# A change to a kernel

A Trainium2 kernel in Tile for eight cores. Each change is traced through the code before it is run; then its result is given, and at the end why.

## The inputs

From the reference program:

~~~python
D_MODEL = 1024
BATCH = 1
SEQ = 512
DEPTH = 1
HEAD_DIM = 128
HEADS_PER_GROUP = 4
DILATED_GROUPS = ((128, 1), (512, 4), (2048, 16))
N_GROUPS = 3
N_ATTN_HEADS = N_GROUPS * HEADS_PER_GROUP
ATTN_QKV_WIDTH = N_ATTN_HEADS * HEAD_DIM
ATTN_OUT_WIDTH = HEADS_PER_GROUP * HEAD_DIM
BAND_BLOCK = 128
LRU_WIDTH = D_MODEL
LRU_HEADS = 4
LRU_HEAD_DIM = LRU_WIDTH // LRU_HEADS
CONV_WIDTH = 4
LRU_C = 8.0
D_FF = 2816
REL_BUCKETS = 32
REL_MAX_DISTANCE = 2048
NORM_EPS = 1e-6
N_BRANCHES = 2
W_IN_COLS = 3 * ATTN_QKV_WIDTH + 2 * LRU_WIDTH + N_BRANCHES * D_MODEL
kernel_name = "hybrid_dilated_attn_rglru_macaron"
_drawn_inputs = setup_float32
def setup_float32(seed: int = 0) -> dict:
    key = jax.random.key(0)
    ks = jax.random.split(key, 32)
    f32 = jnp.float32
    def w(k, shape, fan_in):
        return jax.random.normal(k, shape, f32) * (fan_in ** -0.5)
    def gain(k):
        return 1.0 + 0.05 * jax.random.normal(k, (DEPTH, D_MODEL), f32)
    a0 = jax.random.uniform(ks[20], (DEPTH, LRU_WIDTH), f32, 0.9, 0.999)
    s = a0 ** (1.0 / LRU_C)
    a_param = jnp.log(s) - jnp.log1p(-s)
    return {
        "x": jax.random.normal(ks[0], (BATCH, SEQ, D_MODEL), f32),
        "ffn1_norm_pre": gain(ks[1]),
        "ffn1_norm_post": gain(ks[2]),
        "ffn1_w_gate": w(ks[3], (DEPTH, D_MODEL, D_FF), D_MODEL),
        "ffn1_w_up": w(ks[4], (DEPTH, D_MODEL, D_FF), D_MODEL),
        "ffn1_w_down": w(ks[5], (DEPTH, D_FF, D_MODEL), D_FF),
        "mix_norm_pre": gain(ks[6]),
        "mix_norm_post": gain(ks[7]),
        "w_in": w(ks[8], (DEPTH, D_MODEL, W_IN_COLS), D_MODEL),
        "rel_bias_table": 0.2 * jax.random.normal(ks[9], (REL_BUCKETS, N_ATTN_HEADS), f32),
        "conv_w": w(ks[10], (DEPTH, CONV_WIDTH, LRU_WIDTH), CONV_WIDTH),
        "conv_b": 0.02 * jax.random.normal(ks[11], (DEPTH, LRU_WIDTH), f32),
        "lru_w_x": w(ks[12], (DEPTH, LRU_HEADS, LRU_HEAD_DIM, LRU_HEAD_DIM), LRU_HEAD_DIM),
        "lru_b_x": 0.02 * jax.random.normal(ks[13], (DEPTH, LRU_HEADS, LRU_HEAD_DIM), f32),
        "lru_w_a": w(ks[14], (DEPTH, LRU_HEADS, LRU_HEAD_DIM, LRU_HEAD_DIM), LRU_HEAD_DIM),
        "lru_b_a": 0.02 * jax.random.normal(ks[15], (DEPTH, LRU_HEADS, LRU_HEAD_DIM), f32),
        "lru_a_param": a_param,
        "w_attn_branch": w(ks[16], (DEPTH, ATTN_OUT_WIDTH, D_MODEL), ATTN_OUT_WIDTH),
        "w_rec_branch": w(ks[17], (DEPTH, LRU_WIDTH, D_MODEL), LRU_WIDTH),
        "w_out": w(ks[18], (DEPTH, D_MODEL, D_MODEL), D_MODEL),
        "ffn2_norm_pre": gain(ks[21]),
        "ffn2_norm_post": gain(ks[22]),
        "ffn2_w_gate": w(ks[23], (DEPTH, D_MODEL, D_FF), D_MODEL),
        "ffn2_w_up": w(ks[24], (DEPTH, D_MODEL, D_FF), D_MODEL),
        "ffn2_w_down": w(ks[25], (DEPTH, D_FF, D_MODEL), D_FF),
    }
def setup_float32(seed=0):
    import zlib
    import numpy as np
    out = dict(_drawn_inputs(seed))
    spreads = {}
    factors = {'lru_b_x': 8.0, 'lru_b_a': 8.0, 'ffn2_norm_post': 3.566}
    for name, (base, spread) in spreads.items():
        noise = np.random.default_rng([zlib.crc32(name.encode()), seed]).standard_normal(out[name].shape)
        drawn = base * np.exp(spread * noise) if base else spread * noise
        out[name] = __import__('jax').numpy.asarray(drawn.astype(out[name].dtype))
    for name, factor in factors.items():
        out[name] = (out[name] * factor).astype(out[name].dtype)
    return out
def setup_inputs():
    return {k: jnp.asarray(v).astype(jnp.bfloat16) for k, v in setup_float32(0).items()}
~~~

## The kernel

This version passes the check below. Parts that the changes do not touch are left out, as marked.

~~~python
import math
import numpy as np
import ml_dtypes
import concourse.bass as bass
from concourse import mybir
BF = mybir.dt.bfloat16
F32 = mybir.dt.float32
AF = mybir.ActivationFunctionType
ALU = mybir.AluOpType
AX = mybir.AxisListType
G8 = [list(range(8))]
ALL = ("core_a", "core_b", "hbm")
D = 1024
KT = 8
T = 256
NCH = 2
FF = 352
FT = [(0, 128), (128, 128), (256, 96)]
EPS = 1e-6
MASK = -1.0e30
DEPTH = 3
WARM = 26
FILL = 0.7
L0N = 640
L1N = 384
LN = L0N + 2 * L1N
# ... lines 27 to 45 left out
def _bucket(dist):
    dist = np.asarray(dist)
    nf = np.maximum(dist, 1).astype(np.float64)
    large = 16 + np.floor(np.log(nf / 16) / math.log(2048 / 16) * 16 + 1e-9).astype(np.int64)
    large = np.minimum(large, 31)
    return np.where(dist < 16, dist, large)
def _onehot():
    e = np.zeros((33, LN + 1), np.float32)
    for i in range(L0N + 1):
        d = 385 - i
        e[int(_bucket(d)) if 0 <= d <= 128 else 32, i] = 1.0
    for g, step in ((1, 2), (2, 8)):
        dil = 4 if g == 1 else 16
        for i in range(L1N):
            n = 256 - i
            ok = n >= 0 and n % step == 0 and n // step <= 128
            e[int(_bucket(n // step * dil)) if ok else 32, 1 + L0N + (g - 1) * L1N + i] = 1.0
    return e.astype(ml_dtypes.bfloat16)
def kernel(tc, ins, outs):
    nc = tc.nc
    out = outs[0]
    PE, ACT, DVE, POOL, SP = nc.tensor, nc.scalar, nc.vector, nc.gpsimd, nc.sync
# ... lines 68 to 78 left out
    scratch = nc.dram_tensor("bias_lines", [128, LN], BF)
    pid = SP.partition_id()
    par = SP.snap(pid % 2)
    opp = SP.snap(1 - par)
    hd = SP.snap(pid // 2)
    vpid = DVE.partition_id()
    vpar = DVE.snap(vpid % 2)
    def dram(ap2, offset, dims):
        return bass.AP(ap2, offset, dims)
    from contextlib import ExitStack
    with ExitStack() as es:
        W = es.enter_context(tc.sbuf_pool(name="weights", bufs=1))
        A = es.enter_context(tc.sbuf_pool(name="acts", bufs=1))
        K = es.enter_context(tc.sbuf_pool(name="work", bufs=2))
        PSA = es.enter_context(tc.psum_pool(name="psa", bufs=3))
        PSF = es.enter_context(tc.psum_pool(name="psf", bufs=1))
        PSB = es.enter_context(tc.psum_pool(name="psb", bufs=1))
        PSX = es.enter_context(tc.psum_pool(name="psx", bufs=2))
        def psa(shape, dt=F32, name="psa_t"):
            return PSA.tile(shape, dt, name=name, tag="a")
        def psx(shape, dt=F32, name="psx_t"):
            return PSX.tile(shape, dt, name=name, tag="x")
        x = ins["x"]
        xt = [A.tile([128, D], BF, name=f"xt{i}") for i in range(4)]
        for i in range(2):
            SP.dma_start(out=xt[i][:], in_=x[0, i * 128:(i + 1) * 128, :])
        ident = W.tile([128, 128], BF, name="ident")
        ACT.dma_start(out=ident[:], in_=c_ident[:, :])
        g1b = W.tile([128, KT], BF, name="g1b")
        ACT.dma_start(out=g1b[:], in_=ins["ffn1_norm_pre"][0, :].rearrange("(k p) -> p k", p=128), allow_slow_non_contiguous=True)
        g1T = W.tile([128, KT], F32, name="g1T")
        warm = W.tile([128, 256], BF, name="warm")
        recent = []
        hold = []
        def bulk(dst, src):
            d = SP.dma_start(out=dst, in_=src)
            for m in hold:
                tc.add_manual_dep(d.ins, m.ins.name, mybir.DependencyInfo(mybir.DependencyClass.Sync, mybir.DependencyReason.DATA), reason="leaves the queue to the exchanges")
            hold.clear()
            if len(recent) >= DEPTH:
                tc.add_manual_dep(d.ins, recent[-DEPTH].ins.name, mybir.DependencyInfo(mybir.DependencyClass.Sync, mybir.DependencyReason.DATA), reason="bounded load queue")
            recent.append(d)
        def load_ffn(n):
            wg = W.tile([128, KT, FF], BF, name=f"wg{n}", tag="wg")
            wu = W.tile([128, KT, FF], BF, name=f"wu{n}", tag="wu")
            wd = W.tile([128, 3, D], BF, name=f"wd{n}", tag="wd")
# ... lines 125 to 135 left out
        GN = ("ffn1_norm_post", "mix_norm_pre", "mix_norm_post", "ffn2_norm_pre", "ffn2_norm_post")
        mmat = W.tile([128, 128], F32, name="mmat")
        gin = W.tile([4, 5, 256], BF, name="gin")
        selt = W.tile([4, 128], BF, name="selt")
        lwx = W.tile([128, 2, 128], BF, name="lwx")
        lwa = W.tile([128, 2, 128], BF, name="lwa")
        cw = W.tile([128, 2, 4], BF, name="cw")
        cb = W.tile([128, 2], BF, name="cb")
        lv = W.tile([128, 3], BF, name="lv")
        def small_m():
            POOL.dma_start(out=mmat[:], in_=c_m[:, :])
            POOL.dma_start(out=selt[:], in_=c_sel[:, :])
            for i, n in enumerate(GN):
                POOL.dma_start(out=gin[:, i, :], in_=ins[n][0, :].rearrange("(q c) -> q c", q=4))
        def small_l():
            POOL.dma_start(out=lwx[:], in_=ins["lru_w_x"][0, 0, :, :].rearrange("(o p) f -> p o f", p=128))
            POOL.dma_start(out=lwa[:], in_=ins["lru_w_a"][0, 0, :, :].rearrange("(o p) f -> p o f", p=128))
            for o in range(2):
                POOL.dma_start(out=cw[:, o, :], in_=ins["conv_w"][0, :, o * 128:(o + 1) * 128].rearrange("j p -> p j"), allow_slow_non_contiguous=True)
            POOL.dma_start(out=cb[:], in_=ins["conv_b"][0, :].rearrange("(o p) -> p o", p=128), allow_slow_non_contiguous=True)
            POOL.dma_start(out=lv[:, 0:1], in_=ins["lru_b_x"][0, :, :].rearrange("o p -> p o"), allow_slow_non_contiguous=True)
            POOL.dma_start(out=lv[:, 1:2], in_=ins["lru_b_a"][0, :, :].rearrange("o p -> p o"), allow_slow_non_contiguous=True)
            POOL.dma_start(out=lv[:, 2:3], in_=ins["lru_a_param"][:, :].rearrange("o p -> p o"), allow_slow_non_contiguous=True)
        oh = W.tile([33, LN], BF, name="oh")
        SP.dma_start(out=oh[:, 0:L0N], in_=c_oh[:, bass.ds(opp, L0N)])
        SP.dma_start(out=oh[:, L0N:LN], in_=c_oh[:, L0N + 1:LN + 1])
        tab = W.tile([33, 3], BF, name="tab")
        DVE.memset(tab[:], MASK)
        for g in range(3):
            SP.dma_start(out=tab[0:32, g:g + 1], in_=ins["rel_bias_table"][:, bass.ds(hd + g * 4, 1)], allow_slow_non_contiguous=True)
        xrow = []
        for c in range(NCH):
            t = A.tile([128, 256], BF, name=f"xrow{c}")
            SP.dma_start(out=t[:], in_=x[0, bass.ds(pid * 32 + c * T, 32), :].rearrange("a (q c) -> (a q) c", q=4))
            xrow.append(t)
        w_in = ins["w_in"]
        wq = W.tile([128, KT, 3, 128], BF, name="wq")
        wk = W.tile([128, KT, 3, 128], BF, name="wk")
        wv = W.tile([128, KT, 3, 128], BF, name="wv")
        wl = W.tile([128, KT, 5, 128], BF, name="wl")
        def load_col(dst, off, n=128):
            src = w_in[0, :, bass.ds(off, n)].rearrange("(k p) f -> p k f", p=128)
            for lo in range(0, KT, 4):
                bulk(dst[:, lo:lo + 4], src[:, lo:lo + 4])
        load_col(wl[:, :, 0:2, :].rearrange("p k o f -> p k (o f)"), hd * 256 + 4608, 256)
        for g in range(3):
            load_col(wq[:, :, g, :], hd * 128 + g * 512)
            load_col(wk[:, :, g, :], hd * 128 + (1536 + g * 512))
        for g in range(3):
            load_col(wv[:, :, g, :], hd * 128 + (3072 + g * 512))
        load_col(wl[:, :, 2, :], pid * 128 + 5632)
        load_col(wl[:, :, 3, :], pid * 128 + 6656)
        load_col(wl[:, :, 4, :], pid * 128 + 7680)
        waT = W.tile([128, 4, 128], BF, name="waT")
        wrT = W.tile([128, KT, 128], BF, name="wrT")
        wo = W.tile([128, D], BF, name="wo")
        steps = {}
        def step(name, prio, cost, deps, fn):
            steps[name] = (prio, cost, deps, fn)
        def emit_all():
            done, t = {}, 0.0
            left = dict(steps)
            while left:
                best, soon = None, None
                for n, (prio, cost, deps, fn) in left.items():
                    if any(d not in done for d in deps):
                        continue
                    ready = max([done[d] + lat for d, lat in deps.items()], default=0.0)
                    if ready <= t:
                        if best is None or prio < left[best][0]:
                            best = n
                    elif soon is None or ready < soon:
                        soon = ready
                if best is None:
                    assert soon is not None, list(left)
                    n = int((soon - t) * FILL / 0.13)
                    fill = PSB.tile([128, 1024], F32, name="fill", tag="s") if n else None
# ... lines 213 to 220 left out
        mhalf = W.tile([128, 1], F32, name="mhalf")
        def rstd_of(ms_ap, eps, name, scale=1.0):
            v = K.tile([128, 1], F32, name="v_" + name, tag="rs_v", bufs=4)
            DVE.tensor_scalar(out=v[:], in0=ms_ap, scalar1=scale, scalar2=eps, op0=ALU.mult, op1=ALU.add)
            r = K.tile([128, 1], F32, name="r_" + name, tag="rs_r" + name, bufs=1)
            POOL.tensor_tensor(out=r[:], in0=v[:], in1=mhalf[:], op=ALU.pow)
            return r
        def eng_copy(i, o, a):
            if i % 2 == 0:
                return DVE.tensor_copy(out=o, in_=a)
            return ACT.copy(out=o, in_=a)
        bias = W.tile([128, 896], BF, name="bias")
        dg = W.tile([128, 2, 4, 128], BF, name="dg")
        sm = W.tile([128, 12], F32, name="sm")
        cwf = W.tile([128, 8], F32, name="cwf")
        xrs = A.tile([128, 2, 3 + 512], BF, name="xrs")
        hs = A.tile([128, 512], F32, name="hs")
        kT0 = A.tile([128, 512], BF, name="kT0")
        kT12 = A.tile([128, 2, 256], BF, name="kT12")
        v0 = A.tile([128, 4, 128], BF, name="v0")
        v12 = A.tile([128, 2, 256], BF, name="v12")
        line = K.tile([128, LN], BF, name="line", tag="line", bufs=1)
        def s_warm():
            DVE.memset(warm[:], 0.0)
            POOL.memset(mhalf[:], -0.5)
            pw = psa([128, 512], name="pw")
            for _ in range(WARM):
                PE.matmul(out=pw[:, 0:256], lhsT=warm[:, 0:128], rhs=warm[:], start=True, stop=True)
        def s_gains(i):
            for n in GN[i:i + 1]:
                pgn = psx([128, 256], name="pgn")
                PE.matmul(out=pgn[:], lhsT=selt[:], rhs=gin[:, i, :], start=True, stop=True)
                t = W.tile([128, 256], BF, name="gr_" + n)
                ACT.activation(out=t[:], in_=pgn[:], func=AF.Copy, scale=0.5 if n.startswith("ffn") and n.endswith("post") else 1.0)
                gr[n] = t
        def s_lines(k):
            lo, n, g = ((0, 512, 0), (512, 128, 0), (L0N, L1N, 1), (L0N + L1N, L1N, 2))[k]
            pl = psx([128, 512], name="pl")
            PE.matmul(out=pl[:, 0:n], lhsT=tab[:, g:g + 1].to_broadcast([33, 128]), rhs=oh[:, lo:lo + n], start=True, stop=True)
            ACT.copy(out=line[:, lo:lo + n], in_=pl[:, 0:n])
            if k == 3:
                POOL.dma_start(out=scratch[:, :], in_=line[:])
        def s_bias():
            sc = scratch[:, :]
            POOL.dma_start(out=bias[:, 0:384], in_=bass.AP(sc.tensor, 256, [[LN - 2, 128], [1, 384]]))
            for g in range(2):
                POOL.dma_start(out=bias[:, 384 + g * 256:640 + g * 256], in_=bass.AP(sc.tensor, L0N + g * L1N + 128, [[LN - 1, 128], [1, 256]]))
        def s_taps():
            POOL.tensor_copy(out=cwf[:], in_=cw[:].rearrange("p o j -> p (o j)"))
            for o in range(2):
                for j in range(4):
                    POOL.tensor_scalar(out=dg[:, o, j, :], in0=ident[:], scalar1=cwf[:, o * 4 + j:o * 4 + j + 1], scalar2=None, op0=ALU.mult)
            POOL.memset(xrs[:, :, 0:3], 0.0)
        def s_lruc1():
            DVE.tensor_copy(out=sm[:, 0:2], in_=cb[:])
            DVE.tensor_scalar(out=sm[:, 2:4], in0=lv[:, 0:2], scalar1=0.5, scalar2=None, op0=ALU.mult)
            DVE.tensor_copy(out=sm[:, 6:7], in_=lv[:, 2:3])
            DVE.tensor_scalar(out=sm[:, 7:8], in0=sm[:, 6:7], scalar1=-1.0, scalar2=0.0, op0=ALU.mult, op1=ALU.max)
            ACT.activation(out=sm[:, 8:9], in_=sm[:, 6:7], func=AF.Abs)
            ACT.activation(out=sm[:, 9:10], in_=sm[:, 8:9], func=AF.Exp, scale=-1.0)
            DVE.tensor_scalar(out=sm[:, 10:11], in0=sm[:, 9:10], scalar1=1.0, scalar2=None, op0=ALU.add)
            ACT.activation(out=sm[:, 11:12], in_=sm[:, 10:11], func=AF.Ln)
        def s_lruc2():
            ACT.activation(out=sm[:, 6:7], in_=sm[:, 7:8], func=AF.Tanh)
            DVE.tensor_scalar(out=sm[:, 10:11], in0=sm[:, 10:11], scalar1=-1.0, scalar2=None, op0=ALU.add)
            DVE.tensor_tensor(out=sm[:, 9:10], in0=sm[:, 9:10], in1=sm[:, 10:11], op=ALU.subtract)
            DVE.tensor_tensor(out=sm[:, 9:10], in0=sm[:, 9:10], in1=sm[:, 11:12], op=ALU.add)
            DVE.tensor_tensor(out=sm[:, 9:10], in0=sm[:, 9:10], in1=sm[:, 7:8], op=ALU.add)
            DVE.tensor_scalar(out=sm[:, 4:5], in0=sm[:, 9:10], scalar1=-4.0, scalar2=None, op0=ALU.mult)
            DVE.tensor_scalar(out=sm[:, 5:6], in0=sm[:, 9:10], scalar1=4.0, scalar2=None, op0=ALU.mult)
            DVE.tensor_scalar(out=sm[:, 11:12], in0=sm[:, 9:10], scalar1=-8.0, scalar2=None, op0=ALU.mult)
        class C:
            pass
        cs = []
        for c in range(NCH):
            z = C()
            z.c, z.h = c, xrow[c]
            cs.append(z)
        def open_collective(z, bufs):
            with tc.collective(replica_groups=G8, shared_outs=[b[:] for b in bufs], sems=len(bufs), stream=f"c{z.c}") as cc:
                cc.wait_entry_barrier(synchronizes=[b[:] for b in bufs])
            z.cc, z.sem = cc, dict(zip([id(b) for b in bufs], cc.sems))
        def s_norm0a(z):
            z.u1 = A.tile([128, KT, T], BF, name=f"u1_{z.c}", tag=f"uu{z.c}")
            xs = xt[2 * z.c:2 * z.c + 2]
            ss = [K.tile([128, 1], F32, name="ss0", tag="ss", bufs=4) for t in range(2)]
            junk = [K.tile([128, D], BF, name="junk", tag="junk", bufs=2) for t in range(2)]
            ACT.activation(out=junk[0][:], in_=xs[0][:], func=AF.Square, accum_out=ss[0][:])
            DVE.tensor_tensor_reduce(out=junk[1][:], in0=xs[1][:], in1=xs[1][:], scale=1.0, scalar=0.0, op0=ALU.mult, op1=ALU.add, accum_out=ss[1][:])
            if z.c == 0:
                DVE.tensor_copy(out=g1T[:], in_=g1b[:])
            r = [rstd_of(ss[t][:], EPS, f"x{t}", scale=1.0 / D) for t in range(2)]
            z.xn = []
            for t in range(2):
                xn = K.tile([128, D], BF, name="xn", tag="xn", bufs=2)
                DVE.tensor_scalar(out=xn[:], in0=xs[t][:], scalar1=r[t][:], scalar2=None, op0=ALU.mult)
                z.xn.append(xn)
        def s_norm0b(z, t):
            ut, xn = z.u1, z.xn[t]
            pt = psx([128, KT, 128], BF, name="pt0")
            for k in range(KT):
                PE.transpose(out=pt[:, k, :], in_=xn[:, k * 128:(k + 1) * 128], identity=ident[:])
            DVE.tensor_tensor(out=ut[:, 0:5, t * 128:(t + 1) * 128], in0=pt[:, 0:5, :], in1=g1b[:, 0:5].unsqueeze(2).to_broadcast([128, 5, 128]), op=ALU.mult)
            for k in range(5, KT):
                ACT.activation(out=ut[:, k, t * 128:(t + 1) * 128], in_=pt[:, k, :], func=AF.Copy, scale=g1T[:, k:k + 1])
        def s_up(z, w, rhs, j, part):
            wg, wu, wd = w()
            if j == 0 and part == 0:
                z.ht = K.tile([128, 3, T], BF, name="ht", tag=f"ht{z.c}", bufs=1)
            o, m = FT[j]
            if part == 0:
                z.pg = psa([128, 2, T], name="pg")
            pg = z.pg
            i, ww = part, (wg, wu)[part]
            for k in range(KT):
                PE.matmul(out=pg[0:m, i, :], lhsT=ww[:, k, o:o + m], rhs=rhs(k), start=(k == 0), stop=(k == KT - 1))
            if part == 0:
                return
            th = K.tile([128, T], F32, name="th", tag="th")
            ACT.activation(out=th[0:m, :], in_=pg[0:m, 0, :], func=AF.Tanh, scale=0.5)
            v = K.tile([128, T], F32, name="sv", tag="sv")
            DVE.scalar_tensor_tensor(out=v[0:m, :], in0=th[0:m, :], scalar=1.0, in1=pg[0:m, 0, :], op0=ALU.add, op1=ALU.mult)
            DVE.tensor_tensor(out=z.ht[0:m, j, :].rearrange("p (t s a) -> p s t a", s=8, t=2), in0=v[0:m, :].rearrange("p (s t a) -> p s t a", s=8, t=2),
                              in1=pg[0:m, 1, :].rearrange("p (s t a) -> p s t a", s=8, t=2), op=ALU.mult)
        def send_rows(z, t):
            z.inc += z.cc.remote_dma_broadcast_einops(
                z.recv[t * 64:(t + 1) * 64, :, :], z.part[:, t, :], remote_sem=z.sem[id(z.recv)],
                rearrange="R (S a) (q c) -> S (a q) R c", sizes={"c": 256, "a": 16})
            if t == 1:
                z.cc.wait_inc(z.sem[id(z.recv)], z.inc, acquire=[z.recv[:]])
        def s_down(z, w, t):
            wg, wu, wd = w()
            if t == 0:
                z.part = K.tile([128, 2, D], BF, name="part", tag=f"part{z.c}", bufs=1)
                z.inc = 0
            for n in range(2):
                pd = psa([128, 512], name="pd")
                for j, (o, m) in enumerate(FT):
                    PE.matmul(out=pd[:], lhsT=z.ht[0:m, j, t * 128:(t + 1) * 128], rhs=wd[0:m, j, n * 512:(n + 1) * 512], start=(j == 0), stop=(j == 2))
                eng_copy(n, z.part[:, t, n * 512:(n + 1) * 512], pd[:])
            send_rows(z, t)
        def row_sq(z, src):
            junk = K.tile([128, 256], BF, name="junk2", tag="junk2", bufs=1)
            z.ss = K.tile([128, 1], F32, name="ss1", tag=f"ss{z.c}", bufs=2)
            ACT.activation(out=junk[:], in_=src, func=AF.Square, accum_out=z.ss[:])
        def row_rstd(z, eps):
            pm = psx([128, 1], name="pm")
            PE.matmul(out=pm[:], lhsT=mmat[:], rhs=z.ss[:], start=True, stop=True)
            return rstd_of(pm[:], eps, f"n{z.c}")
        def s_fold(z):
            z.pf = PSF.tile([128, 256], F32, name="pf", tag="pf")
            for r in range(8):
                PE.matmul(out=z.pf[:], lhsT=ident[:], rhs=z.recv[:, r, :], start=(r == 0), stop=(r == 7))
            row_sq(z, z.pf[:])
        def s_post(z, gpost, last):
            z.r1 = row_rstd(z, 4 * EPS)
        def s_post2(z, gpost, last):
            r1 = z.r1
            tmp = K.tile([128, 256], F32, name="ptmp", tag="ptmp", bufs=1)
            DVE.scalar_tensor_tensor(out=tmp[:], in0=z.pf[:], scalar=r1[:], in1=gr[gpost][:], op0=ALU.mult, op1=ALU.mult)
            if last:
                z.ob = K.tile([128, 256], BF, name="ob", tag=f"ob{z.c}", bufs=1)
# ... lines 383 to 387 left out
            h = A.tile([128, 256], F32, name="h", tag=f"h{z.c}", bufs=2)
# ... lines 389 to 391 left out
        def s_pre(z, gpre):
            z.r2 = row_rstd(z, EPS)
        def s_pre2(z, gpre):
            r2 = z.r2
            z.urow = K.tile([128, 256], BF, name="urow", tag=f"urow{z.c}", bufs=1)
            DVE.scalar_tensor_tensor(out=z.urow[:], in0=z.h[:], scalar=r2[:], in1=gr[gpre][:], op0=ALU.mult, op1=ALU.mult)
        def s_gather(z):
            pt = psx([128, 2, 128], BF, name="ptu")
            own = K.tile([128, 4, 2, 32], BF, name="uown", tag=f"uown{z.c}", bufs=1)
            for c2 in range(2):
                PE.transpose(out=pt[:, c2, :], in_=z.urow[:, c2 * 128:(c2 + 1) * 128], identity=ident[:])
            for c2 in range(2):
                z.marker = eng_copy(c2, own[:, :, c2, :].rearrange("p q t -> p t q"), pt[:, c2, :].rearrange("p (t q) -> p t q", q=4))
            inc = z.cc.remote_dma_broadcast_einops(
                z.ug[:].rearrange("p r k t -> p r (k t)"), own[:].rearrange("p q c t -> p (q c t)"),
                remote_sem=z.sem[id(z.ug)], repeat="R p f -> S p R f")
            z.cc.wait_inc(z.sem[id(z.ug)], inc, acquire=[z.ug[:]])
        def new_recv(z):
            z.recv = K.tile([128, 8, 256], BF, name="recv", tag=f"recv{z.c}", bufs=1)
        def s_open1(z):
            new_recv(z)
            z.ug = A.tile([128, 8, KT, 32], BF, name="ugm", tag=f"um{z.c}")
            open_collective(z, [z.recv, z.ug])
        def s_open2(z):
            new_recv(z)
            z.ugm = z.ug
            z.ug = A.tile([128, 8, KT, 32], BF, name="ugf", tag=f"uu{z.c}")
            z.mga = A.tile([128, 8, 128], BF, name="mga", tag=f"ma{z.c}")
            z.mgr = A.tile([128, 8, 256], BF, name="mgr", tag=f"mo{z.c}")
            open_collective(z, [z.mga, z.mgr, z.recv, z.ug])
        def s_open3(z):
            z.uf2 = z.ug
            new_recv(z)
            z.og = A.tile([128, 8, 256], BF, name="og", tag=f"mo{z.c}")
            open_collective(z, [z.recv, z.og])
        def proj(o, lhs, u):
            for k in range(KT):
                PE.matmul(out=o, lhsT=lhs(k), rhs=u(k), start=(k == 0), stop=(k == KT - 1))
        def s_xr(z, o):
            c, ug = z.c, z.ug
            if o == 0:
                z.up = K.tile([128, KT, 128], BF, name="up", tag=f"up{c}", bufs=1)
                z.uf = K.tile([128, KT, T], BF, name="uf", tag=f"uf{c}", bufs=1)
                DVE.tensor_copy(out=z.up[:].rearrange("p k (r t) -> p k r t", r=8), in_=ug[:, :, :, bass.ds(vpar, 16, step=2)].rearrange("p r k t -> p k r t"))
                z.px = psa([128, 2, T], name="pxr")
            px = z.px
            proj(px[:, o, :], lambda k: wl[:, k, o, :], lambda k: ug[:, :, k, :])
            if o == 0:
                return
            ACT.copy(out=xrs[:, :, 3 + c * T:3 + (c + 1) * T], in_=px[:])
        def s_uf(z):
            for r0 in range(2):
                DVE.tensor_copy(out=z.uf[:, 4 * r0:4 * r0 + 4, :].rearrange("p k (r t) -> p k r t", r=8), in_=z.ug[:, :, 4 * r0:4 * r0 + 4, :].rearrange("p r k t -> p k r t"))
        def s_conv(z):
            c = z.c
            pc = psa([128, 2, T], name="pc")
            z.xc = K.tile([128, 2, T], BF, name="xc", tag=f"xc{c}", bufs=1)
            for o in range(2):
                for j in range(4):
                    PE.matmul(out=pc[:, o, :], lhsT=dg[:, o, j, :], rhs=xrs[:, o, c * T + j:c * T + j + T], start=(j == 0), stop=(j == 3))
            for o in range(2):
                ACT.activation(out=z.xc[:, o, :], in_=pc[:, o, :], func=AF.Identity, bias=sm[:, o:o + 1])
        def s_lru(z):
            c, xc = z.c, z.xc
            pg = psa([128, 2, T], name="pgt")
            for i, ww in ((0, lwa), (1, lwx)):
                for o in range(2):
                    PE.matmul(out=pg[:, i, :], lhsT=ww[:, o, :], rhs=xc[:, o, :], start=(o == 0), stop=(o == 1))
            t_ = [K.tile([128, T], F32, name=n, tag=n, bufs=1) for n in ("ta", "tx", "av", "a2", "tl", "m1", "zz")]
            ta, tx, a, a2, tl, m1, zz = t_
            ACT.activation(out=ta[:], in_=pg[:, 0, :], func=AF.Tanh, scale=0.5, bias=sm[:, 3:4])
            ACT.activation(out=a2[:], in_=ta[:], func=AF.Exp, scale=sm[:, 11:12], bias=sm[:, 11:12])
            ACT.activation(out=tl[:], in_=ta[:], func=AF.Tanh, scale=sm[:, 5:6], bias=sm[:, 5:6])
            ACT.activation(out=tx[:], in_=pg[:, 1, :], func=AF.Tanh, scale=0.5, bias=sm[:, 2:3])
            ACT.activation(out=a[:], in_=ta[:], func=AF.Exp, scale=sm[:, 4:5], bias=sm[:, 4:5])
            ri = K.tile([128, T], mybir.dt.int32, name="ri", tag="ri", bufs=1)
            z.scan = (a, a2, tl, tx, m1, zz, ri)
        def s_lru2(z):
            a, a2, tl, tx, m1, zz, ri = z.scan
            DVE.scalar_tensor_tensor(out=zz[:], in0=a2[:], scalar=1.0, in1=tl[:], op0=ALU.add, op1=ALU.mult)
            DVE.tensor_scalar(out=ri[:], in0=zz[:].bitcast(mybir.dt.int32), scalar1=-0.5, scalar2=float(0x5f3759df), op0=ALU.mult, op1=ALU.add)
            rq = ri[:].bitcast(F32)
            DVE.tensor_tensor(out=tl[:], in0=rq, in1=zz[:], op=ALU.mult)
            DVE.scalar_tensor_tensor(out=tl[:], in0=tl[:], scalar=-0.5, in1=rq, op0=ALU.mult, op1=ALU.mult)
            DVE.scalar_tensor_tensor(out=rq, in0=tl[:], scalar=1.5, in1=rq, op0=ALU.add, op1=ALU.mult)
        def s_lru3(z):
            a, a2, tl, tx, m1, zz, ri = z.scan
            DVE.scalar_tensor_tensor(out=m1[:], in0=tx[:], scalar=1.0, in1=z.xc[:, bass.ds(vpar, 1), :].rearrange("p o t -> p (o t)"), op0=ALU.add, op1=ALU.mult)
            rq = ri[:].bitcast(F32)
            DVE.tensor_tensor(out=tl[:], in0=rq, in1=zz[:], op=ALU.mult)
            DVE.scalar_tensor_tensor(out=a2[:], in0=tl[:], scalar=-0.5, in1=rq, op0=ALU.mult, op1=ALU.mult)
            DVE.scalar_tensor_tensor(out=zz[:], in0=a2[:], scalar=1.5, in1=tl[:], op0=ALU.add, op1=ALU.mult)
        def s_scan(z):
            c = z.c
            a, a2, tl, tx, m1, zz, ri = z.scan
            DVE.scalar_tensor_tensor(out=m1[:], in0=zz[:], scalar=0.5, in1=m1[:], op0=ALU.mult, op1=ALU.mult)
            DVE.tensor_tensor_scan(out=hs[:, c * T:(c + 1) * T], data0=a[:], data1=m1[:],
                                   initial=(0.0 if c == 0 else hs[:, c * T - 1:c * T]), op0=ALU.mult, op1=ALU.add)
        def s_yr(z):
            c, ug = z.c, z.ug
            py = psa([128, 2, T], name="py")
            proj(py[:, 0, :], lambda k: wl[:, k, 2, :], lambda k: ug[:, :, k, :])
            y2 = K.tile([128, T], F32, name="y2", tag="y2", bufs=1)
            ACT.activation(out=y2[:], in_=py[:, 0, :], func=AF.Square)
            z.y2, z.py = y2, py
        def s_y2(z):
            y2, py = z.y2, z.py
            DVE.scalar_tensor_tensor(out=y2[:], in0=y2[:], scalar=1.0 / 0.044715, in1=py[:, 0, :], op0=ALU.add, op1=ALU.mult)
        def s_y3(z):
            y2 = z.y2
            z.ty = K.tile([128, T], F32, name="ty", tag=f"ty{c}", bufs=1)
            ACT.activation(out=z.ty[:], in_=y2[:], func=AF.Tanh, scale=0.044715 * math.sqrt(2.0 / math.pi))
        def s_y4(z):
            py = z.py
            DVE.scalar_tensor_tensor(out=z.ty[:], in0=z.ty[:], scalar=1.0, in1=py[:, 0, :], op0=ALU.add, op1=ALU.mult)
        def s_gl(z, i):
            ug = z.ug
            if i == 0:
                z.pgl = psa([128, 2, T], name="pgl")
                z.tg = K.tile([128, 2, T], F32, name="tg", tag=f"tg{z.c}", bufs=1)
            proj(z.pgl[:, i, :], lambda k: wl[:, k, 3 + i, :], lambda k: ug[:, :, k, :])
            if i == 1:
                ACT.activation(out=z.tg[:], in_=z.pgl[:], func=AF.Tanh, scale=0.5)
        def s_q(z):
            z.qT = K.tile([128, 3, 128], BF, name="qT", tag=f"qT{z.c}", bufs=1)
            pq = psa([128, 3, 128], name="pq")
            for g in range(3):
                proj(pq[:, g, :], lambda k: wq[:, k, g, :], lambda k: z.up[:, k, :])
            ACT.activation(out=z.qT[:], in_=pq[:], func=AF.Copy, scale=1.0 / math.sqrt(128.0))
        def s_k(z, h):
            c, ug = z.c, z.ug
            if h == 1:
                proj(z.pk[:, 256:512], lambda k: wk[:, k, 0, :], lambda k: ug[:, :, k, :])
                DVE.tensor_copy(out=kT12[:, :, c * 128:(c + 1) * 128], in_=z.pk[:, 0:256].rearrange("p (g n) -> p g n", g=2))
                ACT.copy(out=kT0[:, c * T:(c + 1) * T], in_=z.pk[:, 256:512])
                return
            z.pk = pk = psa([128, 512], name="pk")
            for g in range(2):
                proj(pk[:, g * 128:(g + 1) * 128], lambda k: wk[:, k, g + 1, :], lambda k: z.up[:, k, :])
        def s_v(z, h):
            c = z.c
            if h == 0:
                z.pv = psa([128, 512], name="pv")
                proj(z.pv[:, 0:256], lambda k: z.up[:, k, :], lambda k: wv[:, k, 1:3, :])
                return
            pv = z.pv
            for t in range(2):
                proj(pv[:, 256 + t * 128:384 + t * 128], lambda k: z.uf[:, k, t * 128:(t + 1) * 128], lambda k: wv[:, k, 0, :])
            ACT.copy(out=v12[:, c, :], in_=pv[:, 0:256])
            ACT.copy(out=v0[:, 2 * c:2 * c + 2, :], in_=pv[:, 256:512].rearrange("p (t n) -> p t n", t=2))
        def geometry(c):
            n0, n1 = (256, 128) if c == 0 else (384, 256)
            return n0, n1, (0 if c == 0 else 128), n0 + 2 * n1
        def s_score(z):
            n0, n1, k0, tot = geometry(z.c)
            ps = PSB.tile([128, 1024], F32, name="ps", tag="s")
# ... lines 548 to 557 left out
            mx = K.tile([128, 1], F32, name="mx", tag="mx")
            DVE.tensor_reduce(out=mx[:], in_=ps[:, 0:tot], axis=AX.X, op=ALU.max, negate=True)
            z.ps, z.mx = ps, mx
        def s_exp(z):
            ps, mx, tot = z.ps, z.mx, geometry(z.c)[3]
            z.pr = K.tile([128, 896], BF, name="pr", tag=f"pr{z.c}", bufs=1)
            den = K.tile([128, 1], F32, name="den", tag="den")
            ACT.activation(out=z.pr[:, 0:tot], in_=ps[:, 0:tot], func=AF.Exp, bias=mx[:], accum_out=den[:])
            z.den = den
        def s_prob(z):
            den, tot = z.den, geometry(z.c)[3]
            rd = K.tile([128, 1], F32, name="rd", tag="rd")
            DVE.reciprocal(out=rd[:], in_=den[:])
            DVE.tensor_scalar(out=z.pr[:, 0:tot], in0=z.pr[:, 0:tot], scalar1=rd[:], scalar2=None, op0=ALU.mult)
        def s_ptrans(z):
            nb = geometry(z.c)[3] // 128
            pt = psx([128, 8, 128], BF, name="ptp")
            for b in range(nb):
                PE.transpose(out=pt[:, b, :], in_=z.pr[:, b * 128:(b + 1) * 128], identity=ident[:])
            z.prT = K.tile([128, 7, 128], BF, name="prT", tag=f"prT{z.c}", bufs=1)
            hb = nb // 2
            DVE.tensor_copy(out=z.prT[:, 0:hb, :], in_=pt[:, 0:hb, :])
            ACT.copy(out=z.prT[:, hb:nb, :], in_=pt[:, hb:nb, :])
        def s_pv(z):
            n0, n1, k0, tot = geometry(z.c)
            vals = [v0[:, (k0 // 128) + i, :] for i in range(n0 // 128)]
            for g in range(2):
                vals += [v12[:, i, g * 128:(g + 1) * 128] for i in range(n1 // 128)]
            po = psx([128, 128], name="po")
            for b, v in enumerate(vals):
                PE.matmul(out=po[:], lhsT=v, rhs=z.prT[:, b, :], start=(b == 0), stop=(b == len(vals) - 1))
            oa = K.tile([128, 128], BF, name="oa", tag=f"oa{z.c}", bufs=1)
            DVE.tensor_copy(out=oa[:], in_=po[:])
            send_all(z, z.mga, oa)
        def send_all(z, dst, src):
            inc = z.cc.remote_dma_broadcast_einops(dst[:], src[:], remote_sem=z.sem[id(dst)], repeat="R p f -> S p R f")
            z.cc.wait_inc(z.sem[id(dst)], inc, acquire=[dst[:]])
        def s_rec(z):
            rc = K.tile([128, T], BF, name="rc", tag=f"rc{z.c}", bufs=1)
            DVE.scalar_tensor_tensor(out=rc[:], in0=hs[:, z.c * T:(z.c + 1) * T], scalar=0.5, in1=z.ty[:], op0=ALU.mult, op1=ALU.mult)
            send_all(z, z.mgr, rc)
        def s_merge_r(z):
            z.pm = psa([128, 512], name="pmr")
            for r in range(8):
                PE.matmul(out=z.pm[:, 0:T], lhsT=wrT[:, r, :], rhs=z.mgr[:, r, :], start=(r == 0), stop=(r == 7))
            z.m2 = K.tile([128, T], F32, name="m2", tag=f"m2{z.c}", bufs=1)
            DVE.scalar_tensor_tensor(out=z.m2[:], in0=z.tg[:, 1, :], scalar=1.0, in1=z.pm[:, 0:T], op0=ALU.add, op1=ALU.mult)
        def s_merge_a(z):
            mga, tg = z.mga, z.tg
            pm = psx([128, T], name="pma")
            for h in range(4):
                PE.matmul(out=pm[:], lhsT=waT[:, h, :], rhs=mga[:, 2 * h:2 * h + 2, :].rearrange("p r i -> p i r"), start=(h == 0), stop=(h == 3))
            m0 = K.tile([128, T], F32, name="m0", tag="m0", bufs=1)
            DVE.scalar_tensor_tensor(out=m0[:], in0=tg[:, 0, :], scalar=1.0, in1=pm[:], op0=ALU.add, op1=ALU.mult)
            z.mt = K.tile([128, T], BF, name="mt", tag=f"mt{z.c}", bufs=1)
            DVE.tensor_tensor(out=z.mt[:].rearrange("p (t s a) -> p s t a", s=8, t=2), in0=m0[:].rearrange("p (s t a) -> p s t a", s=8, t=2),
                              in1=z.m2[:].rearrange("p (s t a) -> p s t a", s=8, t=2), op=ALU.add)
        def s_wout(z):
            z.part = K.tile([128, 2, D], BF, name="part", tag=f"part{z.c}", bufs=1)
            z.inc = 0
            for t in range(2):
                for n in range(2):
                    pd = psa([128, 512], name="pdo")
                    PE.matmul(out=pd[:], lhsT=z.mt[:, t * 128:(t + 1) * 128], rhs=wo[:, n * 512:(n + 1) * 512], start=True, stop=True)
                    eng_copy(n, z.part[:, t, n * 512:(n + 1) * 512], pd[:])
                send_rows(z, t)
        step("warm", 0, 0.213 * WARM, {}, s_warm)
        step("small_l", 2, 0.0, {"small_m": 0.0}, small_l)
        step("small_m", 1, 0.0, {"norm0a_1": 0.0}, small_m)
        for i in range(5):
            step(f"gains{i}", 5, 0.15, {"up1_2_0" if i < 2 else "gather1_0": 0.0, **({f"gains{i - 1}": 0.4} if i else {})}, lambda i=i: s_gains(i))
        step("gains", 0, 0.0, {"gains4": 0.0}, lambda: None)
        step("taps", 3, 0.0, {"small_l": 0.0}, s_taps)
        step("lruc1", 3, 0.0, {"gather1_0": 0.0}, s_lruc1)
        step("lruc", 3, 0.0, {"lruc1": 0.5}, s_lruc2)
        for k in range(4):
            step(f"line{k}", 6, 0.25, {f"line{k - 1}": 0.6} if k else {"gains1": 0.5}, lambda k=k: s_lines(k))
        step("bias", 1, 0.0, {"line3": 6.0, "gather1_0": 0.0}, s_bias)
        def load_mid():
            hold.append(cs[0].marker)
            bulk(waT[:], ins["w_attn_branch"][0, :, :].rearrange("(k p) f -> p k f", p=128))
            bulk(wrT[:], ins["w_rec_branch"][0, :, :].rearrange("(k p) f -> p k f", p=128))
            bulk(wo[:], ins["w_out"][0, :, :])
        ffn2 = []
        step("load2", 0, 0.0, {"down1_1_1": 0.0, "load_mid": 0.0}, lambda: ffn2.append(load_ffn(2)))
        step("load_mid", 0, 0.0, {"gather1_0": 0.0}, load_mid)
        for z in cs:
            c = z.c
            def add(name, prio, cost, deps, fn, *a, z=z, c=c):
                step(f"{name}_{c}", prio + (c if prio < 100 else 40 * c), cost, {(d[1:] if d[0] == "@" else f"{d}_{c}"): l for d, l in deps.items()}, lambda: fn(z, *a))
            o = 1 - c
            add("open1", 0.5, 0.0, {"@warm": 0.0} if c == 0 else {"@norm0a_0": 0.0}, s_open1)
            add("norm0a", 0, 0.0, {"@warm": 0.0} if c == 0 else {"@norm0_1_0": 0.0}, s_norm0a)
            for t in range(2):
                add(f"norm0_{t}", 0, 0.7, {"norm0a": 0.0 if c == 0 else 1.8, **({"@ug1_2_0": 0.0} if c else {}), **({"norm0_0": 0.0} if t else {})}, s_norm0b, t)
            for f, w, base in ((1, lambda: ffn1, 200), (2, lambda: ffn2[0], 600)):
                rhs = (lambda k, z=z: z.u1[:, k, :]) if f == 1 else (lambda k, z=z: z.uf2[:, :, k, :])
                for j in range(3):
                    d = ({"norm0_1": 1.6 + 0.4 * c} if f == 1 else {"gather2": 3.3, "open3": 0.0, "@load2": 0.0}) if j == 0 else {f"up{f}_{j - 1}": 0.0}
                    add(f"ug{f}_{j}", base + j, 1.05, d, s_up, w, rhs, j, 0)
                    add(f"up{f}_{j}", base + j, 1.05, {f"ug{f}_{j}": 0.0}, s_up, w, rhs, j, 1)
                add(f"down{f}_0", base + 3, 1.6, {f"up{f}_2": 1.5, **({"open1": 0} if f == 1 else {})}, s_down, w, 0)
                add(f"down{f}_1", base + 4, 1.6, {f"down{f}_0": 0.0}, s_down, w, 1)
            for n, src, gp, gn in ((1, "down1_1", "ffn1_norm_post", "mix_norm_pre"), (2, "wout", "mix_norm_post", "ffn2_norm_pre"), (3, "down2_1", "ffn2_norm_post", None)):
                turn = {f"@post{n}_0": 0.0} if c == 1 else ({f"@post{n - 1}_1": 0.0} if n > 1 else {})
                add(f"fold{n}", 10, 1.05, {src: {1: 2.8, 2: 2.4, 3: 2.6}[n], **turn}, s_fold)
                add(f"post{n}", 11, 0.1, {f"fold{n}": 0.8, ("@gains1" if n == 1 else "@gains"): 0.4}, s_post, gp, n == 3)
                add(f"postb{n}", 11, 0.0, {f"post{n}": 0.8}, s_post2, gp, n == 3)
                if n < 3:
                    add(f"pre{n}", 12, 0.1, {f"postb{n}": 1.5}, s_pre, gn)
                    add(f"preb{n}", 12, 0.0, {f"pre{n}": 0.8}, s_pre2, gn)
                    add(f"gather{n}", 13, 0.2, {f"preb{n}": 0.6}, s_gather)
                    add(f"open{n + 1}", 14, 0.0, {f"gather{n}": 3.0} if n == 2 else {"gl": 0.0}, (s_open2, s_open3)[n - 1])
            add("xr0", 300, 1.05, {"gather1": 3.3}, s_xr, 0)
            add("xr", 300, 1.05, {"xr0": 0.0}, s_xr, 1)
            add("conv", 20, 1.05, {"xr": 0.7, "@lruc": 3.0}, s_conv)
            add("q", 301, 1.6, {"xr": 0.0}, s_q)
            add("lru", 21, 0.55, {"conv": 0.7, **({"@scan_0": 0.0} if c else {})}, s_lru)
            for a_, b_, l_, f_ in (("lru2", "lru", 1.9, s_lru2), ("lru3", "lru2", 2.0, s_lru3), ("scan", "lru3", 1.5, s_scan)):
                add(a_, 27, 0.0, {b_: l_}, f_)
            add("uf", 300, 0.0, {"q": 0.0}, s_uf)
            add("k12", 302, 1.05, {"q": 0.0}, s_k, 0)
            add("k", 302, 1.05, {"k12": 0.0}, s_k, 1)
            add("v12", 303, 1.05, {"k": 0.0}, s_v, 0)
            add("v", 303, 1.05, {"v12": 0.0, "uf": 0.0}, s_v, 1)
            add("score", 22, 0.6, {"k": 0.8, "@bias": 4.0, **({"@score_0": 0.0, "@v_0": 0.0} if c else {})}, s_score)
            add("yr", 304, 1.05, {"v": 0.0}, s_yr)
            add("gl0", 305, 1.05, {"yr": 0.0}, s_gl, 0)
            add("gl", 305, 1.05, {"gl0": 0.0}, s_gl, 1)
            add("exp", 22, 0.0, {"score": 0.8 + 0.4 * c}, s_exp)
            add("prob", 22, 0.0, {"exp": 0.8 + 0.3 * c}, s_prob)
            add("y2", 22, 0.0, {"yr": 0.5}, s_y2)
            add("y3", 22, 0.0, {"y2": 0.5}, s_y3)
            add("y4", 22, 0.0, {"y3": 0.5}, s_y4)
            add("ptrans", 23, 0.6, {"prob": 0.4}, s_ptrans)
            add("pv", 24, 0.5, {"ptrans": 0.8, "v": 0.8, "open2": 0.0}, s_pv)
            add("rec", 23, 0.0, {"scan": 0.0, "y4": 0.0, "open2": 0.0}, s_rec)
            add("merge_r", 25, 1.05, {"rec": 5.0}, s_merge_r)
            add("merge", 25, 0.55, {"pv": 3.4, "merge_r": 0.0}, s_merge_a)
            add("wout", 26, 1.5, {"merge": 1.1}, s_wout)
        E = mybir.EngineType
        with tc.manual_schedule(engines={E.PE, E.Activation, E.DVE, E.Pool}):
            emit_all()
~~~

## The check

Each version is built for the chip and then run in the instruction-level simulator with its race detector on. The run must end, and the outputs must be finite and agree with the reference within bounds. A version can fail by a data race, a semaphore race, a deadlock, NaN or inf, wrong values, a read of memory that it has not written, or a refusal by the build. The simulator fills memory that was never written with NaN and refuses most reads of bytes that still belong to an earlier tile. Tile gives a tile its slot at its first write; tiles of one tag take their slots in the order in which the code first writes them, while other ready work may be reordered; a deadlock over slots is found when the kernel is built.

## Change 1, to the kernel above

~~~diff
--- before.py
+++ after.py
@@ -183,9 +183,6 @@
             load_col(wk[:, :, g, :], hd * 128 + (1536 + g * 512))
         for g in range(3):
             load_col(wv[:, :, g, :], hd * 128 + (3072 + g * 512))
-        load_col(wl[:, :, 2, :], pid * 128 + 5632)
-        load_col(wl[:, :, 3, :], pid * 128 + 6656)
-        load_col(wl[:, :, 4, :], pid * 128 + 7680)
         waT = W.tile([128, 4, 128], BF, name="waT")
         wrT = W.tile([128, KT, 128], BF, name="wrT")
         wo = W.tile([128, D], BF, name="wo")
@@ -294,7 +291,7 @@
         cs = []
         for c in range(NCH):
             z = C()
-            z.c, z.h = c, xrow[c]
+            z.c, z.h, z.pgs = c, xrow[c], {}
             cs.append(z)
         def open_collective(z, bufs):
             with tc.collective(replica_groups=G8, shared_outs=[b[:] for b in bufs], sems=len(bufs), stream=f"c{z.c}") as cc:
@@ -336,8 +333,13 @@
                 PE.matmul(out=pg[0:m, i, :], lhsT=ww[:, k, o:o + m], rhs=rhs(k), start=(k == 0), stop=(k == KT - 1))
             if part == 0:
                 return
-            th = K.tile([128, T], F32, name="th", tag="th")
+            z.pgs[j] = pg
+        def s_upt(z, j):
+            pg, m = z.pgs[j], FT[j][1]
+            z.th = th = K.tile([128, T], F32, name="th", tag="th")
             ACT.activation(out=th[0:m, :], in_=pg[0:m, 0, :], func=AF.Tanh, scale=0.5)
+        def s_upv(z, j):
+            pg, th, m = z.pgs[j], z.th, FT[j][1]
             v = K.tile([128, T], F32, name="sv", tag="sv")
             DVE.scalar_tensor_tensor(out=v[0:m, :], in0=th[0:m, :], scalar=1.0, in1=pg[0:m, 0, :], op0=ALU.add, op1=ALU.mult)
             DVE.tensor_tensor(out=z.ht[0:m, j, :].rearrange("p (t s a) -> p s t a", s=8, t=2), in0=v[0:m, :].rearrange("p (s t a) -> p s t a", s=8, t=2),
@@ -411,10 +413,11 @@
         def s_open1(z):
             new_recv(z)
             z.ug = A.tile([128, 8, KT, 32], BF, name="ugm", tag=f"um{z.c}")
+            z.um = z.ug
             open_collective(z, [z.recv, z.ug])
         def s_open2(z):
             new_recv(z)
-            z.ugm = z.ug
+            z.um = z.ug
             z.ug = A.tile([128, 8, KT, 32], BF, name="ugf", tag=f"uu{z.c}")
             z.mga = A.tile([128, 8, 128], BF, name="mga", tag=f"ma{z.c}")
             z.mgr = A.tile([128, 8, 256], BF, name="mgr", tag=f"mo{z.c}")
@@ -428,7 +431,7 @@
             for k in range(KT):
                 PE.matmul(out=o, lhsT=lhs(k), rhs=u(k), start=(k == 0), stop=(k == KT - 1))
         def s_xr(z, o):
-            c, ug = z.c, z.ug
+            c, ug = z.c, z.um
             if o == 0:
                 z.up = K.tile([128, KT, 128], BF, name="up", tag=f"up{c}", bufs=1)
                 z.uf = K.tile([128, KT, T], BF, name="uf", tag=f"uf{c}", bufs=1)
@@ -441,7 +444,7 @@
             ACT.copy(out=xrs[:, :, 3 + c * T:3 + (c + 1) * T], in_=px[:])
         def s_uf(z):
             for r0 in range(2):
-                DVE.tensor_copy(out=z.uf[:, 4 * r0:4 * r0 + 4, :].rearrange("p k (r t) -> p k r t", r=8), in_=z.ug[:, :, 4 * r0:4 * r0 + 4, :].rearrange("p r k t -> p k r t"))
+                DVE.tensor_copy(out=z.uf[:, 4 * r0:4 * r0 + 4, :].rearrange("p k (r t) -> p k r t", r=8), in_=z.um[:, :, 4 * r0:4 * r0 + 4, :].rearrange("p r k t -> p k r t"))
         def s_conv(z):
             c = z.c
             pc = psa([128, 2, T], name="pc")
@@ -488,7 +491,7 @@
             DVE.tensor_tensor_scan(out=hs[:, c * T:(c + 1) * T], data0=a[:], data1=m1[:],
                                    initial=(0.0 if c == 0 else hs[:, c * T - 1:c * T]), op0=ALU.mult, op1=ALU.add)
         def s_yr(z):
-            c, ug = z.c, z.ug
+            c, ug = z.c, z.um
             py = psa([128, 2, T], name="py")
             proj(py[:, 0, :], lambda k: wl[:, k, 2, :], lambda k: ug[:, :, k, :])
             y2 = K.tile([128, T], F32, name="y2", tag="y2", bufs=1)
@@ -505,7 +508,7 @@
             py = z.py
             DVE.scalar_tensor_tensor(out=z.ty[:], in0=z.ty[:], scalar=1.0, in1=py[:, 0, :], op0=ALU.add, op1=ALU.mult)
         def s_gl(z, i):
-            ug = z.ug
+            ug = z.um
             if i == 0:
                 z.pgl = psa([128, 2, T], name="pgl")
                 z.tg = K.tile([128, 2, T], F32, name="tg", tag=f"tg{z.c}", bufs=1)
@@ -519,7 +522,7 @@
                 proj(pq[:, g, :], lambda k: wq[:, k, g, :], lambda k: z.up[:, k, :])
             ACT.activation(out=z.qT[:], in_=pq[:], func=AF.Copy, scale=1.0 / math.sqrt(128.0))
         def s_k(z, h):
-            c, ug = z.c, z.ug
+            c, ug = z.c, z.um
             if h == 1:
                 proj(z.pk[:, 256:512], lambda k: wk[:, k, 0, :], lambda k: ug[:, :, k, :])
                 DVE.tensor_copy(out=kT12[:, :, c * 128:(c + 1) * 128], in_=z.pk[:, 0:256].rearrange("p (g n) -> p g n", g=2))
@@ -635,6 +638,9 @@
         step("bias", 1, 0.0, {"line3": 6.0, "gather1_0": 0.0}, s_bias)
         def load_mid():
             hold.append(cs[0].marker)
+            load_col(wl[:, :, 2, :], pid * 128 + 5632)
+            load_col(wl[:, :, 3, :], pid * 128 + 6656)
+            load_col(wl[:, :, 4, :], pid * 128 + 7680)
             bulk(waT[:], ins["w_attn_branch"][0, :, :].rearrange("(k p) f -> p k f", p=128))
             bulk(wrT[:], ins["w_rec_branch"][0, :, :].rearrange("(k p) f -> p k f", p=128))
             bulk(wo[:], ins["w_out"][0, :, :])
@@ -656,7 +662,9 @@
                     d = ({"norm0_1": 1.6 + 0.4 * c} if f == 1 else {"gather2": 3.3, "open3": 0.0, "@load2": 0.0}) if j == 0 else {f"up{f}_{j - 1}": 0.0}
                     add(f"ug{f}_{j}", base + j, 1.05, d, s_up, w, rhs, j, 0)
                     add(f"up{f}_{j}", base + j, 1.05, {f"ug{f}_{j}": 0.0}, s_up, w, rhs, j, 1)
-                add(f"down{f}_0", base + 3, 1.6, {f"up{f}_2": 1.5, **({"open1": 0} if f == 1 else {})}, s_down, w, 0)
+                    add(f"upt{f}_{j}", 1, 0.0, {f"up{f}_{j}": 0.1}, s_upt, j)
+                    add(f"upv{f}_{j}", 1, 0.0, {f"upt{f}_{j}": 0.4}, s_upv, j)
+                add(f"down{f}_0", base + 3, 1.6, {f"upv{f}_2": 0.9, **({"open1": 0} if f == 1 else {})}, s_down, w, 0)
                 add(f"down{f}_1", base + 4, 1.6, {f"down{f}_0": 0.0}, s_down, w, 1)
             for n, src, gp, gn in ((1, "down1_1", "ffn1_norm_post", "mix_norm_pre"), (2, "wout", "mix_norm_post", "ffn2_norm_pre"), (3, "down2_1", "ffn2_norm_post", None)):
                 turn = {f"@post{n}_0": 0.0} if c == 1 else ({f"@post{n - 1}_1": 0.0} if n > 1 else {})
@@ -667,7 +675,7 @@
                     add(f"pre{n}", 12, 0.1, {f"postb{n}": 1.5}, s_pre, gn)
                     add(f"preb{n}", 12, 0.0, {f"pre{n}": 0.8}, s_pre2, gn)
                     add(f"gather{n}", 13, 0.2, {f"preb{n}": 0.6}, s_gather)
-                    add(f"open{n + 1}", 14, 0.0, {f"gather{n}": 3.0} if n == 2 else {"gl": 0.0}, (s_open2, s_open3)[n - 1])
+                    add(f"open{n + 1}", 14, 0.0, {f"gather{n}": 3.0} if n == 2 else {"q": 0.0}, (s_open2, s_open3)[n - 1])
             add("xr0", 300, 1.05, {"gather1": 3.3}, s_xr, 0)
             add("xr", 300, 1.05, {"xr0": 0.0}, s_xr, 1)
             add("conv", 20, 1.05, {"xr": 0.7, "@lruc": 3.0}, s_conv)
@@ -682,8 +690,8 @@
             add("v", 303, 1.05, {"v12": 0.0, "uf": 0.0}, s_v, 1)
             add("score", 22, 0.6, {"k": 0.8, "@bias": 4.0, **({"@score_0": 0.0, "@v_0": 0.0} if c else {})}, s_score)
             add("yr", 304, 1.05, {"v": 0.0}, s_yr)
-            add("gl0", 305, 1.05, {"yr": 0.0}, s_gl, 0)
-            add("gl", 305, 1.05, {"gl0": 0.0}, s_gl, 1)
+            add("gl0", 305 if c == 0 else 330, 1.05, ({"yr": 0.0} if c == 0 else {"pv": 0.0}), s_gl, 0)
+            add("gl", 305 if c == 0 else 330, 1.05, {"gl0": 0.0, **({"pv": 0.0} if c else {})}, s_gl, 1)
             add("exp", 22, 0.0, {"score": 0.8 + 0.4 * c}, s_exp)
             add("prob", 22, 0.0, {"exp": 0.8 + 0.3 * c}, s_prob)
             add("y2", 22, 0.0, {"yr": 0.5}, s_y2)
@@ -692,8 +700,8 @@
             add("ptrans", 23, 0.6, {"prob": 0.4}, s_ptrans)
             add("pv", 24, 0.5, {"ptrans": 0.8, "v": 0.8, "open2": 0.0}, s_pv)
             add("rec", 23, 0.0, {"scan": 0.0, "y4": 0.0, "open2": 0.0}, s_rec)
-            add("merge_r", 25, 1.05, {"rec": 5.0}, s_merge_r)
-            add("merge", 25, 0.55, {"pv": 3.4, "merge_r": 0.0}, s_merge_a)
+            add("merge_r", 25, 1.05, {"rec": 3.6, "gl": 0.5}, s_merge_r)
+            add("merge", 25, 0.55, {"pv": 3.4, "merge_r": 0.0, "gl": 0.0}, s_merge_a)
             add("wout", 26, 1.5, {"merge": 1.1}, s_wout)
         E = mybir.EngineType
         with tc.manual_schedule(engines={E.PE, E.Activation, E.DVE, E.Pool}):
~~~

### Trace

1. The hunks in order.
 - The setup loses `load_col(wl[:, :, 2, :]...)` and its two companions (`wl` outputs 2, 3, 4).
 - `z.pgs` is a new dict.
 - `s_up` is split: matmuls stay, tanh goes to `s_upt`, the two DVE ops to `s_upv` (tags `th`, `sv`, PSUM tag `a`).
 - `s_open1` and `s_open2` set `z.um`; `z.ugm` goes.
 - `s_xr`, `s_uf`, `s_yr`, `s_gl`, `s_k` read `z.um`.
 - `load_mid` gains the three `wl` loads.
 - New steps `upt`, `upv`; `down` hangs on `upv{f}_2`.
 - `open2` hangs on `q` instead of `gl`.
 - `gl0_1` and `gl_1` wait for `pv`; `merge_r` and `merge` gain `gl`.

2. Who writes `wl[:, :, 2:5]` before its first read? `load_mid` has prio 0 and needs only `gather1_0`. The readers are `yr` and `gl`, and `yr_0` sits behind `v`, `k`, `q`, `xr` and `xr0`, the last with `gather1: 3.3`. So the loads are emitted first and the reads take tile dependencies on them. `xr` reads only outputs 0 and 1, still loaded in setup. `bulk` puts the hold on the first of the six new transfers; `cs[0].marker` is set in `s_gather`, already emitted. The offset uses `pid`, an SP value, on an SP transfer.

3. Could those loads form a cycle? The held one waits for an ACT copy emitted before it, the others for the transfer three earlier. None waits for a later matmul. A conservative overlap with `xr` would only delay it.

4. Does `z.um` name the right buffer? Before `open2` it is the `ugm` tile from `s_open1`; `s_xr` uses it there. In `s_open2`, `z.um = z.ug` comes before `z.ug` is rebound, so it is still `ugm`. `uf`, `k`, `yr` and `gl`, which may now come after `open2`, read `z.um`. `s_gather` of round 1 uses `z.ug`, but `open2` follows `q`, `xr`, `xr0`, `gather1`. Tag `um{c}` has no second tile, so nothing reclaims `ugm` under the late reads. A use of `z.ugm` in left-out lines cannot be judged.

5. Does the earlier `open2` claim buffers still in use? `recv{c}`: the old tile's reader is `s_fold`, emitted before `gather1`. `uu{c}`: the old tile is `u1`, read by FFN1, whose `down1_1` precedes `fold1`. `ma` is fresh, and `mo` gets its first tile. The entry barrier names all four, so peers send only after it. Old-round waits on `z.cc` were emitted in `s_down` and `s_gather`. Every releasing reader stands earlier, so the barrier has no cycle.

6. `z.th` is one attribute for three `j`. Can `upt_1` overwrite it before `upv_0`? Let `up_0` end at t. `ug_1` runs to t+1.05; `upt_0` (ready t+0.1, prio 1) is then taken ahead of `up_1` at 200. `up_1` ends at t+2.1. `upv_0` was ready at t+1.45; `upt_1` is ready at t+2.2. On equal prio the test is strict `<`, and `upv_0` was inserted before `upt_1`, so it goes first. The same holds for `j` 1 to 2, and for chunk 1 with its own `z`. All three `ht` slices are thus written in order before `down`, which follows `upv_2`. How `done` is stamped is left out; the dict order serves both readings.

7. PSUM tag `a` has three slots and readers now lag. Could PE need a slot whose last reader is emitted behind a copy of the blocked tile? Per chunk, `pg_j` is held until `upv_j`, emitted after `up_{j+1}` and before `ug_{j+2}`: at most two held. At the FFN1 handover: `up_2` of chunk 0 ends at t; `ug_0` of chunk 1 ends at 1.05, `up_0` at 2.1, then `upv_2`; `down` is ready at 3.0; `ug_1` ends at 3.15, and `down1_0_0` is taken. Held are chunk 1's `pg_0` (its `upv` pending) and `pg_1` (half written). One slot is left: the first `pd` takes it, its copy is emitted at once, and the second `pd` can reuse it. `down1_1_0` does the same while `pg_1` stays open. This needs any free slot to serve, not strict rotation; Tile allocates slots from the free pool.

8. The FFN2 overlap with chunk 1's mixer. `py_1` is held from `yr_1` to `y4_1`, about three steps. Worst run: `yr_1`, `ug2_0`, `up2_0`, then `ug2_1` or `gl0_1` takes the third slot. At the end of that step `y4_1` is ready and emitted, so `py_1` is released before another allocation. Alternatively `pg_0`, `pg_1` and then `pgl` fill the slots; next `upv_0` is emitted, `gl_1` allocates nothing, and `merge_r_1` waits 0.5 after `gl`, so it finds a slot. The third slot is reached, a fourth is not.

9. `th` and `sv` have two buffers. One `th` per chunk can be outstanding, so two suffice. `sv` is produced and consumed inside one `s_upv`.

10. Operand rules of the split. The first DVE op reads `th` from SBUF and `pg[..., 0, :]`; the second reads `v` and `pg[..., 1, :]`. Each has one PSUM tensor input, within the Trainium skill's PSUM page limit of one. Each gate group finishes before the up group starts in that bank, and clearing written-bits leaves data alone, as the same page states.

11. `z.tg` is written by `s_gl`. Formerly `open2` after `gl` ordered it before `rec` and `merge_r`; that wait is gone. The new `"gl": 0.5` on `merge_r` and `"gl": 0.0` on `merge` restore it. For chunk 1, `gl0` waits for `pv`, which needs `ptrans`, `v`, `open2`; none needs `gl`, so the step graph stays acyclic.

12. `s_y3` tags `ty{c}` with the outer `c`, which is 1 for both chunks. `ty` of chunk 1 must wait for `rec_0`. `rec_0` needs `scan_0`, `y4_0` and the earlier `open2_0`, so its emission is not pushed later by that edge.

13. Weighing: no certain fault appears. The riskiest access is the delayed read of `pg` under three shared slots, closed by prio 1 on `upv` and the `0.4` edge that put it before `ug_{j+2}`. The late `ugm` reads are closed by `z.um = z.ug` before the rebind. The forecast is a pass, with a slot deadlock as the residual risk.

Verdict before the run: it passes the check (chance of passing: 82 in 100).

### Result

The version passed the check.

## Why change 1 passed

A near version read memory that it had not written, or went out of bounds:

~~~text
concourse.bass_interp.WorkerFailure: Worker process crashed during simulation: 1 (exit code 1), 2 (exit code 1), 3 (exit code 1), 4 (exit code 1), 5 (exit code 1), 6 (exit code 1)
Worker 1 raised RuntimeError: Attempt to read data for sbuf tensor ugf_771 (id: 124) accessed memory that's potentially conflicting with
- u1_0_232 (line 301, id: 48)
~~~

From that version to this one:

~~~diff
--- before.py
+++ after.py
@@ -414,8 +414,9 @@
             new_recv(z)
             z.ug = A.tile([128, 8, KT, 32], BF, name="ugm", tag=f"um{z.c}")
+            z.um = z.ug
             open_collective(z, [z.recv, z.ug])
         def s_open2(z):
             new_recv(z)
-            z.ugm = z.ug
+            z.um = z.ug
             z.ug = A.tile([128, 8, KT, 32], BF, name="ugf", tag=f"uu{z.c}")
             z.mga = A.tile([128, 8, 128], BF, name="mga", tag=f"ma{z.c}")
@@ -431,5 +432,5 @@
                 PE.matmul(out=o, lhsT=lhs(k), rhs=u(k), start=(k == 0), stop=(k == KT - 1))
         def s_xr(z, o):
-            c, ug = z.c, z.ug
+            c, ug = z.c, z.um
             if o == 0:
                 z.up = K.tile([128, KT, 128], BF, name="up", tag=f"up{c}", bufs=1)
@@ -444,5 +445,5 @@
         def s_uf(z):
             for r0 in range(2):
-                DVE.tensor_copy(out=z.uf[:, 4 * r0:4 * r0 + 4, :].rearrange("p k (r t) -> p k r t", r=8), in_=z.ug[:, :, 4 * r0:4 * r0 + 4, :].rearrange("p r k t -> p k r t"))
+                DVE.tensor_copy(out=z.uf[:, 4 * r0:4 * r0 + 4, :].rearrange("p k (r t) -> p k r t", r=8), in_=z.um[:, :, 4 * r0:4 * r0 + 4, :].rearrange("p r k t -> p k r t"))
         def s_conv(z):
             c = z.c
@@ -491,5 +492,5 @@
                                    initial=(0.0 if c == 0 else hs[:, c * T - 1:c * T]), op0=ALU.mult, op1=ALU.add)
         def s_yr(z):
-            c, ug = z.c, z.ug
+            c, ug = z.c, z.um
             py = psa([128, 2, T], name="py")
             proj(py[:, 0, :], lambda k: wl[:, k, 2, :], lambda k: ug[:, :, k, :])
@@ -508,5 +509,5 @@
             DVE.scalar_tensor_tensor(out=z.ty[:], in0=z.ty[:], scalar=1.0, in1=py[:, 0, :], op0=ALU.add, op1=ALU.mult)
         def s_gl(z, i):
-            ug = z.ug
+            ug = z.um
             if i == 0:
                 z.pgl = psa([128, 2, T], name="pgl")
@@ -522,5 +523,5 @@
             ACT.activation(out=z.qT[:], in_=pq[:], func=AF.Copy, scale=1.0 / math.sqrt(128.0))
         def s_k(z, h):
-            c, ug = z.c, z.ug
+            c, ug = z.c, z.um
             if h == 1:
                 proj(z.pk[:, 256:512], lambda k: wk[:, k, 0, :], lambda k: ug[:, :, k, :])
~~~

The change could most easily have broken where `open2` now follows `q` instead of `gl`. At priority 14 it comes before `uf`, `k`, `yr` and `gl` (300 and up), and `s_open2` rebinds `z.ug` to `ugf`. That tile shares tag `uu{c}` with `u1` and is filled only by `s_gather` of round 2. `z.um = z.ug`, placed before the rebind, keeps the late readers on `ugm`, whose tag `um{c}` has no second tile.

The near version lacks that name: `s_uf`, `s_k`, `s_yr` and `s_gl` read `z.ug`, so they read `ugf` before any peer filled it. Its message names exactly this pair: a read of `ugf_771` on memory conflicting with `u1_0_232`, chunk 0's slot `uu0`. The reading instruction is not named; likely the copy in `s_uf`, the first of these readers emitted after `open2`. `s_xr` precedes `q`, so it read the right tile either way.

Before the change, the edge `"gl": 0.0` on `open2` put the rebind after the last such reader. The deciding rule, that the simulator refuses most reads of bytes that still belong to an earlier tile, comes from the message and the stated check. What a chip would compute in the near version: not run.

The trace in hindsight. Step 4 decided it: the late readers stay on `ugm`.

Step 7 is false in "ug_0 of chunk 1 ends at 1.05". Both `norm0` steps of chunk 1 run between `ug1_2_0` and `up1_2_0`, and `ug1_0_1` waits 2.0 after the second. With printed costs it is ready 0.95 after `up1_2_0` ends and finishes at 2.0 or later. `down1_0_0`, ready near 1.45, then precedes `up1_0_1` (203 against 240). So "Held are chunk 1's `pg_0`... and `pg_1`" is also false: only `pg_0` is held, and `down1_1_0` (204) also precedes `up1_0_1`, so no `pg_1` "stays open". Step 7's "emitted after `up_{j+1}`" fails for `j` 1 of chunk 0: with printed costs `upv1_1_0` becomes ready during `norm0_0_1` and goes out before `norm0_1_1`, hence before `up1_2_0`; the bound of two held tiles stands. Step 6's "`up_1` at 200" is a slip: `base + j` gives 201, and the order is the same.

Steps 6 to 8 rest on how `emit_all` advances time, partly left out; step 4 left `z.ugm` open. The pass settles the slot-deadlock doubts in steps 7, 8 and 12 for this build.

To carry over. When a step that rebinds a shared attribute such as `z.ug` is moved earlier, list every step emitted after it that reads the attribute, and check that each still names the tile that has been filled.
